# A change to a kernel

A Trainium2 kernel in Tile. Each change is traced through the code before it is run; then its result is given, and at the end why.

## The inputs

From the reference program:

~~~python
D_MODEL = 1024
BATCH = 1
SEQ = 2048
DEPTH = 1
DEC_BATCH = 1
DEC_SEQ = 512
PAST_LEN = 128
HEAD_DIM = 64
A_HEADS = 8
A_WIDTH = A_HEADS * HEAD_DIM
B_HEADS = 4
B_QK_WIDTH = 2 * B_HEADS * HEAD_DIM
B_WIDTH = B_HEADS * 2 * HEAD_DIM
D_MIX = A_WIDTH + B_WIDTH
IN_SPLITS = (A_WIDTH, A_WIDTH, A_WIDTH, A_WIDTH, B_QK_WIDTH, B_QK_WIDTH, B_WIDTH, B_WIDTH)
D_IN_PROJ = A_WIDTH * 4 + B_QK_WIDTH * 2 + B_WIDTH * 2
DILATED_PATTERNS = ((128, 1), (512, 4), (2048, 16))
BAND_BLOCK = 64
DENSE_Q_BLOCK = 128
ROPE_THETA = 500000.0
ROPE_DIM = HEAD_DIM // 4
NORM_EPS = 1e-6
MASK_VALUE = -1e30
kernel_name = "hybrid_dilated_diff_encoder"
_drawn_inputs = setup_inputs
def setup_inputs(seed: int = 0) -> dict:
    key = jax.random.key(seed)
    ks = jax.random.split(key, 16)
    f32 = jnp.float32
    return {
        "x_prompt": jax.random.normal(ks[0], (BATCH, SEQ, D_MODEL), f32),
        "x_sample": jax.random.normal(ks[1], (DEC_BATCH, DEC_SEQ, D_MODEL), f32),
        "c_prompt": jax.random.normal(ks[2], (BATCH, D_MODEL), f32),
        "c_sample": jax.random.normal(ks[3], (DEC_BATCH, D_MODEL), f32),
        "w_in": jax.random.normal(ks[4], (DEPTH, D_MODEL, D_IN_PROJ), f32) * D_MODEL ** -0.5,
        "w_out": jax.random.normal(ks[5], (DEPTH, D_MIX, D_MODEL), f32) * D_MIX ** -0.5,
        "g_pre": 1.0 + 0.02 * jax.random.normal(ks[6], (DEPTH, D_MODEL), f32),
        "g_post": 1.0 + 0.02 * jax.random.normal(ks[7], (DEPTH, D_MODEL), f32),
        "w_ada": jax.random.normal(ks[8], (DEPTH, D_MODEL, 3 * D_MODEL), f32) * (0.5 * D_MODEL ** -0.5),
        "b_ada": 0.01 * jax.random.normal(ks[9], (DEPTH, 3 * D_MODEL), f32),
        "lam_q1": 0.1 * jax.random.normal(ks[10], (DEPTH, HEAD_DIM), f32),
        "lam_k1": 0.1 * jax.random.normal(ks[11], (DEPTH, HEAD_DIM), f32),
        "lam_q2": 0.1 * jax.random.normal(ks[12], (DEPTH, HEAD_DIM), f32),
        "lam_k2": 0.1 * jax.random.normal(ks[13], (DEPTH, HEAD_DIM), f32),
        "g_sub": 1.0 + 0.02 * jax.random.normal(ks[14], (DEPTH, 2 * HEAD_DIM), f32),
    }
def setup_inputs(seed=0):
    import zlib
    import numpy as np
    out = dict(_drawn_inputs(seed))
    spreads = {}
    factors = {'g_pre': 6.734,
     'g_post': 8.0,
     'b_ada': 3.918,
     'lam_q1': 8.0,
     'lam_q2': 3.569,
     'g_sub': 8.0}
    for name, (base, spread) in spreads.items():
        noise = np.random.default_rng([zlib.crc32(name.encode()), seed]).standard_normal(out[name].shape)
        drawn = base * np.exp(spread * noise) if base else spread * noise
        out[name] = __import__('jax').numpy.asarray(drawn.astype(out[name].dtype))
    for name, factor in factors.items():
        out[name] = (out[name] * factor).astype(out[name].dtype)
    return out
~~~

## The kernel

This version passes the check below.

~~~python
import math
from contextlib import ExitStack
import concourse.bass as bass
import concourse.tile as tile
from concourse import mybir
from concourse._compat import with_exitstack
F32 = mybir.dt.float32
F32R = mybir.dt.float32r
F16 = mybir.dt.float16
BF16 = mybir.dt.bfloat16
I32 = mybir.dt.int32
AF = mybir.ActivationFunctionType
ALU = mybir.AluOpType
AX = mybir.AxisListType
PSUM = bass.MemoryType.PSUM
DRAM = bass.MemoryType.DRAM
P = 128
D = 1024
KT = 8
EPS = 1e-6
BIG = 2.0 ** 60
LN2 = math.log(2.0)
OFF = [1, 0, 0]
MCF = [2.5, 2.5]
MCA = [1, 1]
PPB, HLB, WPB, HB = 5, 4, 4, 2
AQ = 1
LEAD = [0, 0, 0, 0]
OPC = [0, 20, 24, 24, 30]
ORDER = (0, 4, 1, 5, 2, 6, 3, 7)
@with_exitstack
def hybrid_kernel(ctx, tc, x_p, x_s, w_in, w_ada, w_out, cvec, cols, lamv, gsub,
                  tab, m23, m1, ident, out_p, out_s):
    nc = tc.nc
    X = {"p": x_p, "s": x_s}
    OUT = {"p": out_p, "s": out_s}
    SQ = {r: X[r].shape[0] for r in "ps"}
    NSB = {r: SQ[r] // 512 for r in "ps"}
    TAB0 = {"p": 0, "s": SQ["p"] // P}
    RI = {"p": 0, "s": 1}
    ROWS = {r: NSB[r] > 1 for r in "ps"}
    SMAX = max(SQ.values())
    NU = len(ORDER)
    NTM = SMAX // P
    const = ctx.enter_context(tc.tile_pool(name="const", bufs=1))
    big = ctx.enter_context(tc.tile_pool(name="big", bufs=1))
    kv = ctx.enter_context(tc.tile_pool(name="kv", bufs=2))
    qp = ctx.enter_context(tc.tile_pool(name="qp", bufs=2))
    ev = ctx.enter_context(tc.tile_pool(name="ev", bufs=2))
    pp = ctx.enter_context(tc.tile_pool(name="pp", bufs=PPB))
    hl = ctx.enter_context(tc.tile_pool(name="hl", bufs=HLB))
    at = ctx.enter_context(tc.tile_pool(name="at", bufs=1))
    tn = ctx.enter_context(tc.tile_pool(name="tn", bufs=6))
    stack_wp = ctx.enter_context(ExitStack())
    wp = stack_wp.enter_context(tc.tile_pool(name="wp", bufs=WPB))
    dr = ctx.enter_context(tc.tile_pool(name="dr", bufs=1, space=DRAM))
    at_buf = at.tile([P, 12288], F16, tag="at", name="at")
    at_n = {3: 0, 2: 0}
    def at_pair(n, *dims):
        i = at_n[n]
        at_n[n] = (i + 1) % n
        w = 12288 // n // 2
        out = []
        for x in range(2):
            t = at_buf[:, (2 * i + x) * w:(2 * i + x) * w + math.prod(dims)]
            names = "abc"[:len(dims)]
            out.append(t.rearrange(f"p ({' '.join(names)}) -> p {' '.join(names)}",
                                   **dict(zip(names[1:], dims[1:]))))
        return out
    PS = {}
    def psum(sw, sc, pj, pv):
        if PS:
            PS["stack"].close()
        st = PS["stack"] = ctx.enter_context(ExitStack())
        PS["w"] = sw
        for tag, n in (("sc", sc), ("pj", pj), ("pv", pv)):
            PS[tag] = st.enter_context(tc.tile_pool(name=f"ps_{tag}{sw}", bufs=n, space=PSUM))
    def PT(shape, tag):
        return T(PS[tag], shape, F32, tag)
    psum(512, 3, 3, 2)
    uid = [0]
    def nm(s):
        uid[0] += 1
        return f"{s}_{uid[0]}"
    RARE = ("p2", "g2", "g3", "G", "E", "S", "mg", "ag")
    def T(pool, shape, dt, tag, **kw):
        if tag in RARE:
            kw = {"bufs": 2}
        return pool.tile(shape, dt, tag=tag, name=nm(tag), **kw)
    def C(shape, dt, name):
        return const.tile(shape, dt, tag=name, name=name)
    mm = nc.tensor.matmul
    act = nc.scalar.activation
    V = nc.vector
    def smul(out, in_, s):
        V.tensor_scalar_mul(out, in_, s)
    id_sb = C([P, P], F32, "id_sb")
    nc.sync.dma_start(id_sb, ident)
    cc = C([P, KT, 2], F32, "cc")
    nc.sync.dma_start(cc, cvec)
    cols_sb = C([P, 42], F32, "cols")
    nc.sync.dma_start(cols_sb, cols)
    tab_sb = C([P, tab.shape[1], 32], F32, "tab_sb")
    nc.sync.dma_start(tab_sb, tab)
    gsub_sb = C([P, 1], F32, "gsub_sb")
    nc.sync.dma_start(gsub_sb, gsub)
    lam_sb = T(hl, [P, 4, 64], F32, "hl")
    nc.sync.dma_start(lam_sb, lamv.partition_broadcast(P))
    EPS_T = EPS
    mhalf = C([P, 1], F32, "mhalf")
    nc.gpsimd.memset(mhalf, -0.5)
    h_dram = {(r, c): dr.tile([P, 2, KT, 512], F16, tag=f"h{r}{c}", name=f"h{r}{c}")
              for r in "ps" for c in range(NSB[r])}
    y_dram = {r: [dr.tile([P, KT, 512], F32, tag=f"y{r}{c}", name=f"y{r}{c}") for c in range(NSB[r])]
              for r in "ps"}
    gg_dram = dr.tile([KT, 2, P], F32, tag="gg", name="gg")
    vb = {r: [dr.tile([4, SQ[r] // 4 + 32, 256], F16, tag=f"vb{r}{i}", name=f"vb{r}{i}") for i in range(2)]
          for r in "ps"}
    lt = T(pp, [P, 64], F32, "pp")
    ld = C([P, 2], F32, "ld")
    for i in range(2):
        V.tensor_tensor_reduce(lt, lam_sb[:, 2 * i, :], lam_sb[:, 2 * i + 1, :], 1.0, 0.0,
                               ALU.mult, ALU.add, ld[:, i:i + 1])
    le = C([P, 2], F32, "le")
    act(le, ld, AF.Exp)
    lam = C([P, 1], F32, "lam")
    V.scalar_tensor_tensor(lam, le[:, 0:1], 0.8 - 0.6, le[:, 1:2], op0=ALU.add, op1=ALU.subtract)
    nlam = C([P, 1], F32, "nlam")
    smul(nlam, lam, -1.0)
    lp1 = C([P, 1], F32, "lp1")
    V.scalar_tensor_tensor(lp1, lam, 0.0, nlam, op0=ALU.add, op1=ALU.max)
    V.tensor_scalar_add(lp1, lp1, 1.0)
    sigc = C([P, 1], F32, "sigc")
    V.reciprocal(sigc, lp1)
    smul(sigc, sigc, 2.0 ** 13)
    def pow2(e_out, inv_out, src, name):
        g = T(tn, [P, 1], F32, "p2")
        V.tensor_scalar_max(g, src, 1e-30)
        V.tensor_scalar(e_out.bitcast(I32), g.bitcast(I32), 0x7F800000, None, op0=ALU.bitwise_and)
        V.tensor_scalar(inv_out.bitcast(I32), e_out.bitcast(I32), 0x7F800000, None, op0=ALU.bitwise_xor)
    one_sb = C([1, P], F32, "one_sb")
    nc.gpsimd.memset(one_sb, 1.0)
    def allmax(col, tag="pv"):
        tp = PT([P, 512], tag)
        nc.tensor.transpose(tp[0:1, 0:P], col, id_sb)
        m = T(tn, [1, 1], F32, "am1")
        V.reduce_max(m, tp[0:1, 0:P], axis=AX.X)
        bc = PT([P, 512], tag)
        mm(bc[:, 0:1], lhsT=one_sb, rhs=m, start=True, stop=True)
        return bc[:, 0:1]
    RAW = {}
    def raw_load(n):
        raw = T(big, [P, KT, 512], F32, "raw", bufs=1)
        nc.sync.dma_start(raw, w_in[ORDER[n]])
        RAW[n] = raw
    th = C([P, KT, 2], F32, "cth")
    act(th, cc, AF.Tanh, scale=0.5)
    smul(cc, cc, 0.5)
    V.scalar_tensor_tensor(cc, th, 1.0, cc, op0=ALU.add, op1=ALU.mult)
    def silu_c():
        scp = T(ev, [P, KT, 32], F32, "tk")
        nc.gpsimd.memset(scp, 0.0)
        nc.gpsimd.tensor_copy(scp[:, :, 0:2], cc)
        return scp
    def ada(ps, wa, scp, b0):
        pr = PT([P, 512], "pj")
        for half in range(2):
            for t in range(4):
                mm(pr[32 * t:32 * t + 32, :], lhsT=scp[:, 4 * half + t, :], rhs=wa[4 * half + t],
                   start=half == 0, stop=half == 1)
        md = T(hl, [P, 512], F32, "hl")
        act(md, pr, AF.Copy)
        for q in range(4):
            mm(ps[:, b0 + q, :], lhsT=md[:, q * P:(q + 1) * P], rhs=cols_sb[:, 40:42], start=True, stop=True)
    mod = C([P, 16, 2], F32, "mod")
    gs, sh, ish = {}, {}, {}
    def modulation():
        ps = PT([P, 16, 2], "pv")
        scp = silu_c()
        was = []
        for n in range(4):
            if n < 2:
                t = T(big, [P, KT, 512], F32, "h", bufs=HB)
                halves = t[:, 0:4], t[:, 4:8]
            elif n == 2:
                halves = [T(kv, [P, KT // 2, 512], F32, "K") for _ in range(2)]
            else:
                halves = [T(wp, [P, KT // 2, 512], F32, "w") for _ in range(2)]
            for h, wh in enumerate(halves):
                nc.sync.dma_start(wh, w_ada[n][:, 4 * h:4 * h + 4])
            was.append([wh[:, k, :] for wh in halves for k in range(4)])
        yield
        for n, wa in enumerate(was):
            ada(ps, wa, scp, 4 * n)
        yield
        V.tensor_tensor(mod, ps, cols_sb[:, 0:16, None].to_broadcast([P, 16, 2]), op=ALU.add)
        for r in "ps":
            i = RI[r]
            gs[r] = C([P, KT], F32, f"gs{r}")
            sh[r] = C([P, KT], F32, f"sh{r}")
            ish[r] = C([P, 1], F32, f"ish{r}")
            V.scalar_tensor_tensor(gs[r], mod[:, 8:16, i], 1.0, cols_sb[:, 24:32], op0=ALU.add, op1=ALU.mult)
            g2 = T(tn, [P, 2], F32, "g2")
            V.tensor_reduce(g2[:, 0:1], gs[r], axis=AX.X, op=ALU.max, apply_absolute_value=True)
            V.tensor_reduce(g2[:, 1:2], mod[:, 0:8, i], axis=AX.X, op=ALU.max, apply_absolute_value=True)
            G = T(tn, [P, 1], F32, "G")
            V.tensor_add(G, g2[:, 0:1], g2[:, 1:2])
            E = T(tn, [P, 1], F32, "E")
            S = T(tn, [P, 1], F32, "S")
            pow2(E, S, allmax(G, "pj"), f"h{r}")
            smul(ish[r], E, 2.0 ** -8)
            smul(S, S, 2.0 ** 7)
            smul(sh[r], mod[:, 0:8, i], S)
            smul(gs[r], gs[r], S)
    gcol = C([P, KT, 2], F32, "gcol")
    def gate_half(n):
        wa = T(big, [P, KT, 512], F32, "raw", bufs=1)
        nc.sync.dma_start(wa, w_ada[4 + n])
        yield 0.0
        ps = PT([P, 4, 2], "pv")
        ada(ps, [wa[:, k, :] for k in range(KT)], silu_c(), 0)
        yield 2.5
        f = slice(4 * n, 4 * n + 4)
        V.tensor_tensor(gcol[:, f], ps, cols_sb[:, 16 + 4 * n:20 + 4 * n, None].to_broadcast([P, 4, 2]), op=ALU.add)
        V.tensor_tensor(gcol[:, f], gcol[:, f], cols_sb[:, 32 + 4 * n:36 + 4 * n, None].to_broadcast([P, 4, 2]),
                        op=ALU.mult)
        yield 0.0
        if n == 1:
            gT = PT([16, P], "pv")
            nc.tensor.transpose(gT, gcol.rearrange("p k r -> p (k r)"), id_sb)
            gs16 = T(ev, [16, P], F32, "o")
            act(gs16, gT, AF.Copy)
            nc.sync.dma_start(gg_dram.rearrange("k r i -> (k r) i"), gs16)
        yield 0.0
    isw = C([P, 8], F32, "isw")
    W = {}
    WS = {}
    def raw_scale(n):
        g, raw = ORDER[n], RAW[n]
        mg = T(tn, [P, 8], F32, "mg")
        for q in range(KT):
            V.tensor_reduce(mg[:, q:q + 1], raw[:, q, :], axis=AX.X, op=ALU.max, apply_absolute_value=True)
            yield 0.0
        ag = T(tn, [P, 1], F32, "ag")
        V.reduce_max(ag, mg, axis=AX.X)
        E = T(tn, [P, 1], F32, "E")
        S = C([P, 1], F32, f"wS{g}")
        pow2(E, S, allmax(ag), f"w{g}")
        smul(isw[:, g:g + 1], E, 2.0 ** -13)
        smul(S, S, 2.0 ** 12)
        WS[n] = S
        yield 0.0
    def raw_split(n, i):
        g, raw, S = ORDER[n], RAW[n], WS[n]
        w = T(wp, [P, KT, 2, 256], F16, "w")
        W[g, ("wqg", "wkv")[i]] = w
        for q in range(4):
            src = raw[:, 2 * q:2 * q + 2, 256 * i:256 * i + 256]
            dst = w[:, 2 * q:2 * q + 2]
            act(dst[:, :, 0, :], src, AF.Copy, scale=S)
            V.scalar_tensor_tensor(dst[:, :, 1, :], src, S, dst[:, :, 0, :], op0=ALU.mult, op1=ALU.subtract)
            yield 0.0
    U = {}
    def unit_scalars(r, g):
        u = {}
        s = T(tn, [P, 8], F32, "us", bufs=3)
        iS = s[:, 0:1]
        V.tensor_mul(iS, ish[r], isw[:, g:g + 1])
        u["nsc"] = s[:, 1:2]
        V.tensor_scalar(s[:, 1:2], iS, iS, -(2.0 ** 35), op0=ALU.mult, op1=ALU.mult)
        V.tensor_scalar_min(s[:, 1:2], s[:, 1:2], -(2.0 ** -60))
        u["sc"] = s[:, 2:3]
        smul(s[:, 2:3], s[:, 1:2], -1.0)
        u["hg"] = s[:, 3:4]
        smul(s[:, 3:4], iS, 0.5)
        if g >= 4:
            kap = s[:, 4:5]
            V.tensor_scalar(kap, lp1, iS, 2.0 ** 5, op0=ALU.mult, op1=ALU.mult)
            u["k2"] = s[:, 5:6]
            V.tensor_scalar(s[:, 5:6], kap, kap, 1.0 / 128, op0=ALU.mult, op1=ALU.mult)
            u["kb"] = s[:, 6:7]
            V.tensor_scalar(s[:, 6:7], kap, s[:, 3:4], 1.0 - (0.8 - 0.6), op0=ALU.mult, op1=ALU.mult)
        else:
            u["ca"] = s[:, 4:5]
            V.tensor_scalar(s[:, 4:5], iS, s[:, 3:4], 2.0 ** 4, op0=ALU.mult, op1=ALU.mult)
            rs = s[:, 5:6]
            V.reciprocal(rs, s[:, 2:3])
            smul(s[:, 1:2], s[:, 1:2], 2.0 * LN2)
            m0, m9 = (0, 992) if r == "p" else (480 - 32 * (SQ[r] // P - 1), 480 + SQ[r] // 4)
            mk = T(qp, [P, m9 - m0 + 768], BF16, "mask" + r, bufs=1)
            for src, dst in ((m23[:, m0:m9], mk[:, 0:m9 - m0]), (m1.rearrange("p a b -> p (a b)"), mk[:, m9 - m0:])):
                t = T(pp, [P, 1024], F32, "pp")[:, 0:src.shape[1]]
                nc.sync.dma_start(t, src)
                V.tensor_scalar(dst, t, rs, 0.5, op0=ALU.mult, op1=ALU.mult)
            u["m23"], u["m0"] = mk[:, 0:m9 - m0], m0
            u["m1"] = mk[:, m9 - m0:].rearrange("p (a b) -> p a b", a=3)
        U[r, g].update(u)
    HT = {}
    def rsqrt_mean(ss, scale):
        v = T(tn, [P, 1], F32, "rv")
        V.tensor_scalar(v, ss, scale, EPS, op0=ALU.mult, op1=ALU.add)
        o = T(tn, [P, 1], F32, "ro")
        nc.gpsimd.tensor_tensor(o, v, mhalf, op=ALU.pow)
        return o
    def spill_h(r, c):
        nc.sync.dma_start(h_dram[r, c], HT[r, c])
    def load_h(r, c):
        hT = T(big, [P, 2, KT, 512], F16, "h", bufs=HB)
        for q in range(4):
            nc.sync.dma_start(hT[:, q // 2, 4 * (q % 2):4 * (q % 2) + 4, :],
                              h_dram[r, c][:, q // 2, 4 * (q % 2):4 * (q % 2) + 4, :])
        HT[r, c] = hT
    def norm_x(r, c):
        xv = X[r].rearrange("(c p j) d -> c p j d", p=P, j=4)
        xs = []
        for j in range(4):
            xt = T(pp, [P, D], F32, "pp")
            nc.sync.dma_start(xt, xv[c, :, j, :])
            ss = T(tn, [P, 1], F32, "ss")
            jk = T(hl, [P, D], BF16, "hl")
            act(jk, xt, AF.Square, accum_out=ss)
            smul(xt, xt, rsqrt_mean(ss, 1.0 / D))
            xs.append(xt)
            yield 0.05
        XN[r, c] = xs
    XN = {}
    def make_h(r, c):
        yield from norm_x(r, c)
        xs = XN[r, c]
        hT = T(big, [P, 2, KT, 512], F16, "h", bufs=HB)
        HT[r, c] = hT
        for k in range(KT):
            tp = PT([P, 4, P], "sc")
            for j in range(4):
                nc.tensor.transpose(tp[:, j, :], xs[j][:, k * P:(k + 1) * P], id_sb)
            yield 0.7
            h32 = T(hl, [P, 512], F32, "hl")
            act(h32, tp, AF.Identity, scale=gs[r][:, k:k + 1], bias=sh[r][:, k:k + 1])
            V.tensor_copy(hT[:, 0, k, :], h32)
            V.tensor_sub(hT[:, 1, k, :], h32, hT[:, 0, k, :])
            yield 0.05
        spill_h(r, c)
    def first_h(r):
        for _ in norm_x(r, 0):
            pass
        xs = XN[r, 0]
        xT = [T(kv, [P, 4, 512], F32, "V") for _ in range(2)]
        for j in range(4):
            for h in range(2):
                tp = PT([P, 4, P], "sc")
                for k in range(4):
                    nc.tensor.transpose(tp[:, k, :], xs[j][:, (4 * h + k) * P:(4 * h + k + 1) * P], id_sb)
                act(xT[h][:, :, j * P:(j + 1) * P], tp, AF.Copy)
        yield
        hT = T(big, [P, 2, KT, 512], F16, "h", bufs=HB)
        HT[r, 0] = hT
        for k in range(KT):
            xk = xT[k // 4][:, k % 4, :]
            act(hT[:, 0, k, :], xk, AF.Identity, scale=gs[r][:, k:k + 1], bias=sh[r][:, k:k + 1])
            V.tensor_scalar(xk, xk, gs[r][:, k:k + 1], sh[r][:, k:k + 1], op0=ALU.mult, op1=ALU.add)
            V.tensor_sub(hT[:, 1, k, :], xk, hT[:, 0, k, :])
        spill_h(r, 0)
        yield
    TERMS = ((0, 0), (0, 1), (1, 0))
    def rope(q32, t0):
        x = q32[:, :, :, 0:16]
        cs = tab_sb[:, t0:t0 + 2, None, 0:16].to_broadcast([P, 2, 2, 16])
        sn = tab_sb[:, t0:t0 + 2, None, 16:24].to_broadcast([P, 2, 2, 8])
        sp = tab_sb[:, t0:t0 + 2, None, 24:32].to_broadcast([P, 2, 2, 8])
        t1 = T(ev, [P, 2, 2, 16], F32, "rp1")
        t2 = T(ev, [P, 2, 2, 16], F32, "rp2")
        nc.gpsimd.tensor_mul(t1, x, cs)
        nc.gpsimd.tensor_mul(t2[:, :, :, 0:8], x[:, :, :, 8:16], sn)
        nc.gpsimd.tensor_mul(t2[:, :, :, 8:16], x[:, :, :, 0:8], sp)
        nc.gpsimd.tensor_add(x, t1, t2)
    def kv_proj(r, g, c):
        w = W[g, "wkv"]
        u = U[r, g]
        hT = HT[r, c]
        isB = g >= 4
        for pr in range(2):
            ps = PT([P, 2, 256], "pj")
            for jj in range(2):
                j = 2 * pr + jj
                for k in range(KT):
                    for i, (a, b) in enumerate(TERMS):
                        mm(ps[:, jj, :], lhsT=hT[:, a, k, j * P:(j + 1) * P], rhs=w[:, k, b, :],
                           start=(k == 0 and i == 0), stop=(k == KT - 1 and i == 2))
                    if k % 2:
                        yield 0.66
            t0 = 4 * c + 2 * pr
            k32 = T(ev, [P, 2, 2, 64], F32, "q32")
            act(k32.rearrange("p a b d -> p a (b d)"), ps[:, :, 0:128], AF.Copy, scale=2.0 ** -19)
            Vt = u["V"][:, t0:t0 + 2, :]
            if isB:
                vh, vl = Vt[:, :, 0:128], Vt[:, :, 128:256]
                pv = ps[:, :, 128:256]
            else:
                v4 = Vt.rearrange("p t (m a b) -> p (t m) a b", m=2, b=64)
                vh, vl = v4[:, :, 0, :], v4[:, :, 1, :]
                pv = ps[:, :, 128:256].rearrange("p t (m b) -> p t m b", b=64)
            act(vh, pv, AF.Copy, scale=2.0 ** -18)
            V.scalar_tensor_tensor(vl, pv, 2.0 ** -18, vh, op0=ALU.mult, op1=ALU.subtract)
            rope(k32, TAB0[r] + t0)
            tk = T(ev, [P, 512], F16, "tk")
            if isB:
                t4 = tk.rearrange("p (t m s d) -> p t m s d", t=2, m=2, s=2)
                x = c % 2 if ROWS[r] else 0
                act(t4[:, :, :, x, :], k32, AF.Copy)
                V.tensor_sub(t4[:, :, :, 1 - x, :], k32, t4[:, :, :, x, :])
                nc.sync.dma_start_transpose(
                    out=u["K"][:, t0:t0 + 2, :, :].rearrange("p t m k -> p (t m) k"), in_=tk)
            else:
                t4 = tk.rearrange("p (m t s d) -> p t m s d", t=2, m=2, s=2)
                act(t4[:, :, :, 0, :], k32, AF.Copy)
                V.tensor_sub(t4[:, :, :, 1, :], k32, t4[:, :, :, 0, :])
                for m in range(2):
                    nc.sync.dma_start_transpose(
                        out=u["K"][:, m, 2 * pr:2 * pr + 2, 16 + P * c:16 + P * (c + 1)],
                        in_=tk[:, 256 * m:256 * m + 256])
                nc.sync.dma_start(
                    u["vb"][2 * pr:2 * pr + 2, 16 + P * c:16 + P * (c + 1), :].rearrange("t p d -> p t d"), Vt)
            yield 0.05
    def new_unit(r, g):
        S = SQ[r]
        Cc = S // 4
        u = U[r, g] = {}
        x = "" if r == "p" else r
        kt = T(kv, [P, 2 * S + 256], F16, "K" + x, bufs=2)
        if g >= 4:
            u["K"] = kt[:, :2 * S].rearrange("p (t m k) -> p t m k", m=2, k=P)
        else:
            u["K"] = kt.rearrange("p (m j i) -> p m j i", m=2, j=4)
            nc.gpsimd.memset(u["K"][:, :, :, 0:16], 0.0)
            nc.gpsimd.memset(u["K"][:, :, :, 16 + Cc:32 + Cc], 0.0)
            u["vb"] = vb[r][g % 2]
        u["V"] = T(kv, [P, S // P, 256], F16, "V" + x, bufs=2)
    def load_v1(r, g, c):
        v1 = T(kv, [P, 5, 256], F16, "V1", bufs=2)
        u = U[r, g]
        for j in range(4):
            nc.sync.dma_start(
                v1[32 * j:32 * j + 32, :, :],
                u["vb"][j, 128 * c:128 * c + 160, :].rearrange("(w u) d -> u w d", u=32))
        u["V1", c] = v1
    def qg_proj(r, g, c):
        w = W[g, "wqg"]
        u = U[r, g]
        hT = HT[r, c]
        Qc = T(qp, [P, 4, 2, 2, P], F16, "Qc", bufs=2)
        for pr in range(2):
            ps = PT([P, 2, 256], "pj")
            for jj in range(2):
                j = 2 * pr + jj
                for k in range(KT):
                    for i, (a, b) in enumerate(TERMS):
                        mm(ps[:, jj, 0:128], lhsT=hT[:, a, k, j * P:(j + 1) * P], rhs=w[:, k, b, 0:128],
                           start=(k == 0 and i == 0), stop=(k == KT - 1 and i == 2))
                    if k % 4 == 3:
                        yield 0.7
            t0 = 4 * c + 2 * pr
            q32 = T(ev, [P, 2, 2, 64], F32, "q32")
            act(q32.rearrange("p a b d -> p a (b d)"), ps[:, :, 0:128], AF.Copy,
                scale=2.0 ** -19 * (1.0 if g >= 4 else 0.5 / LN2))
            rope(q32, TAB0[r] + t0)
            tq = T(ev, [P, 4, 4, 64], F16, "tq")
            qv = q32.rearrange("p t m d -> p (t m) d")
            hs, l0, l1 = (slice(0, 2), 2, 3) if g >= 4 and ROWS[r] else (slice(0, 4, 3), 1, 2)
            act(tq[:, :, hs, :], qv[:, :, None, :].to_broadcast([P, 4, 2, 64]), AF.Copy)
            V.tensor_sub(tq[:, :, l0, :], qv, tq[:, :, 0, :])
            V.tensor_copy(tq[:, :, l1, :], tq[:, :, l0, :])
            nc.sync.dma_start_transpose(
                out=Qc[:, 2 * pr:2 * pr + 2].rearrange("p t m s k -> p (t m s) k"),
                in_=tq.rearrange("p a b d -> p (a b d)"))
            yield 0.05
        ps = PT([P, 512], "pj")
        for k in range(KT):
            for i, (a, b) in enumerate(TERMS):
                mm(ps, lhsT=w[:, k, b, 128:256], rhs=hT[:, a, k, :],
                   start=(k == 0 and i == 0), stop=(k == KT - 1 and i == 2))
            yield 0.65
        th = T(qp, [P, 512], F32, "sg", bufs=3)
        act(th, ps, AF.Tanh, scale=u["hg"])
        V.scalar_tensor_tensor(th, th, 1.0, ps, op0=ALU.add, op1=ALU.mult)
        u["Q", c], u["sg", c] = Qc, th
        yield 0.05
    yam = C([P, sum(NSB.values()), 8], F32, "yam")
    y_made = {}
    def y_out(r, g, c, y):
        V.tensor_reduce(yam[:, c + (r == "s") * NSB["p"], g:g + 1], y, axis=AX.X, op=ALU.max,
                        apply_absolute_value=True)
        nc.sync.dma_start(y_dram[r][c][:, g, :], y)
        y_made[r, c] = y_made.get((r, c), 0) + 1
    class ItemB:
        def __init__(self, r, g, c, j, st):
            self.a = r, g, c, j, st
        def front(self):
            r, g, c, j, st = self.a
            u = U[r, g]
            S = SQ[r]
            HW = min(1024, S)
            NH = S // HW
            K = u["K"]
            Qc = u["Q", c]
            Z = T(tn, [P, 4], F32, "Z")
            pt = {}
            for m in range(2):
                nb = T(tn, [P, 2], F32, "nb")
                pss = []
                for hf in range(NH):
                    ps = PT([P, PS["w"]], "sc")
                    pss.append(ps)
                    for n in range(HW // 512):
                        t = hf * 8 + n * 4
                        mm(ps[:, n * 512:(n + 1) * 512], lhsT=Qc[:, j, m, 0, :], rhs=K[:, t:t + 4, m, :],
                           start=True, stop=False)
                    for n in range(HW // 512):
                        t = hf * 8 + n * 4
                        x = slice(64 * n, 64 * n + 64) if ROWS[r] else slice(0, P)
                        mm(ps[:, n * 512:(n + 1) * 512], lhsT=Qc[x, j, m, 1, :], rhs=K[x, t:t + 4, m, :],
                           start=False, stop=True)
                    V.tensor_scalar(ps[:, :HW], ps[:, :HW], u["nsc"], nb[:, 0:1] if hf else 3e38,
                                    op0=ALU.mult, op1=ALU.min, accum_out=nb[:, hf:hf + 1])
                    yield 0.43 * (HW // 512)
                if m == 0:
                    yield "mid"
                for hf in range(NH):
                    pt[m, hf] = T(pp, [P, 1024], F32, "pp")
                    act(pt[m, hf][:, :HW], pss[hf][:, :HW], AF.Exp, scale=-1.0, bias=nb[:, NH - 1:NH],
                        accum_out=Z[:, 2 * m + hf:2 * m + hf + 1])
            yield "late"
            rz = T(tn, [P, 4], F32, "rz")
            if NH == 2:
                zs = T(tn, [P, 2], F32, "zs")
                V.tensor_add(zs, Z[:, 0::2], Z[:, 1::2])
            else:
                zs = Z[:, 0::2]
            V.reciprocal(rz[:, 0:2], zs)
            V.tensor_scalar(rz[:, 2:3], zs[:, 0:1], rz[:, 1:2], nlam, op0=ALU.mult, op1=ALU.mult)
            nc.gpsimd.tensor_tensor(rz[:, 3:4], rz[:, 0:1], sigc, op=ALU.mult)
            self.ah, self.al = at_pair(3, S // P, P)
            self.lo = []
            for hf in range(NH):
                a = pt[1, hf][:, :HW]
                V.scalar_tensor_tensor(a, a, rz[:, 2:3], pt[0, hf][:, :HW], op0=ALU.mult, op1=ALU.add)
                hi = T(hl, [P, 1024], F16, "hl")
                act(hi[:, :HW], a, AF.Copy, scale=rz[:, 3:4])
                nc.sync.dma_start_transpose(out=self.ah[:, hf * 8:hf * 8 + HW // P, :], in_=hi[:, :HW])
                self.lo.append((a, hi[:, :HW], rz[:, 3:4]))
        def tail1(self):
            HW = min(1024, SQ[self.a[0]])
            for hf, (a, hi, sg) in enumerate(self.lo):
                lo = T(hl, [P, 1024], F16, "hl")
                V.scalar_tensor_tensor(lo[:, :HW], a, sg, hi, op0=ALU.mult, op1=ALU.subtract)
                nc.sync.dma_start_transpose(out=self.al[:, hf * 8:hf * 8 + HW // P, :], in_=lo[:, :HW])
            yield 0.0
        def tail2(self):
            r, g, c, j, st = self.a
            u = U[r, g]
            NT = SQ[r] // P
            Vv = u["V"]
            po = PT([P, 512], "pv")
            for i, (a, b) in enumerate(((self.ah, 0), (self.ah, 1), (self.al, 0))):
                for k in range(NT):
                    mm(po[:, :128], lhsT=a[:, k, :], rhs=Vv[:, k, 128 * b:128 * b + 128],
                       start=(k == 0 and i == 0), stop=(k == NT - 1 and i == 2))
                    if k % 4 == 3:
                        yield 0.23
            self.o = T(ev, [P, P], F32, "o")
            jk = T(ev, [P, P], BF16, "ojk", bufs=1)
            ss = T(tn, [P, 1], F32, "ss")
            act(jk, po[:, :128], AF.Square, accum_out=ss)
            act(self.o, po[:, :128], AF.Copy)
            v = T(tn, [P, 1], F32, "rv")
            nc.gpsimd.tensor_scalar(v, ss, u["k2"], EPS_T, op0=ALU.mult, op1=ALU.add)
            self.rst = T(tn, [P, 1], F32, "ro")
            nc.gpsimd.tensor_tensor(self.rst, v, mhalf, op=ALU.pow)
            nc.gpsimd.tensor_tensor(self.rst, self.rst, u["kb"], op=ALU.mult)
            yield 0.05
        def tail3(self):
            r, g, c, j, st = self.a
            u = U[r, g]
            act(self.o, self.o, AF.Copy, scale=self.rst)
            pt_ = PT([P, 512], "pv")
            nc.tensor.transpose(pt_[:, :128], self.o, id_sb)
            yield 0.1
            if "yt" not in st:
                st["yt"] = T(qp, [P, 4, P], F32, "yt")
            V.scalar_tensor_tensor(st["yt"][:, j, :], pt_[:, :128], gsub_sb, u["sg", c][:, j * P:(j + 1) * P],
                                   op0=ALU.mult, op1=ALU.mult)
            if j == 3:
                y_out(r, g, c, st["yt"].rearrange("p a b -> p (a b)"))
    def krange(r, c):
        k0, k1 = max(0, c - 2), min(SQ[r] // 512, c + 3)
        return k0, k1 - k0
    class ItemA:
        def __init__(self, r, g, c, h, bb, st):
            self.a = r, g, c, h, bb, st
        def front(self):
            r, g, c, h, bb, st = self.a
            u = U[r, g]
            S = SQ[r]
            k0, nk = krange(r, c)
            Cc = P * nk
            NA = Cc + 256
            o = 0 if NA <= 512 else 512 - Cc
            m1 = slice(o + Cc, o + NA)
            NB = S // P
            b = 4 * c + bb
            K = u["K"]
            Qc = u["Q", c]
            ps = PT([P, PS["w"]], "sc")
            for s in range(2):
                for j in range(4):
                    mm(ps[32 * j:32 * j + 32, o:o + Cc], lhsT=Qc[:, j, h, s, 32 * bb:32 * bb + 32],
                       rhs=K[:, h, j, 16 + P * k0:16 + P * k0 + Cc], start=s == 0, stop=s == 1)
            yield 0.53 * Cc / 512
            kw = K[:, h, :, 32 * b:32 * b + 64].rearrange("p j (w u) -> p w j u", w=2)
            for s in range(2):
                for j in range(4):
                    mm(ps[32 * j:32 * j + 32, m1], lhsT=Qc[:, j, h, s, 32 * bb:32 * bb + 32], rhs=kw,
                       start=s == 0, stop=s == 1)
            yield 0.22
            sb = self.sb = T(pp, [P, 1024], F32, "pp")
            nb = T(tn, [P, 2], F32, "nb")
            mo = 480 - 32 * b + P * k0 - u["m0"]
            V.tensor_tensor_reduce(sb[:, :Cc], ps[:, o:o + Cc], u["m23"][:, mo:mo + Cc],
                                   u["nsc"], 3e38, ALU.add, ALU.min, nb[:, 0:1])
            V.tensor_tensor_reduce(sb[:, Cc:NA], ps[:, m1],
                                   u["m1"][:, 0 if b == 0 else 2 if b == NB - 1 else 1, :],
                                   u["nsc"], nb[:, 0:1], ALU.add, ALU.min, nb[:, 1:2])
            yield "mid"
            self.Z = Z = T(tn, [P, 4], F32, "Z")
            act(sb[:, :NA], sb[:, :NA], AF.Exp, scale=-1.0, bias=nb[:, 1:2], accum_out=Z[:, 0:1])
            yield "late"
        def tail1(self):
            r, g, c, h, bb, st = self.a
            Cc = P * krange(r, c)[1]
            NA = Cc + 256
            sb, Z = self.sb, self.Z
            if ("ah", h) not in st:
                st["ah", h], st["al", h] = at_pair(2, 4, Cc // P + 2, P)
            smul(Z[:, 1:2], Z[:, 0:1], 2.0 ** -14)
            rz = Z[:, 2:3]
            V.reciprocal(rz, Z[:, 1:2])
            hi = T(hl, [P, 1024], F16, "hl")
            act(hi[:, :NA], sb[:, :NA], AF.Copy, scale=rz)
            lo = T(hl, [P, 1024], F16, "hl")
            V.scalar_tensor_tensor(lo[:, :NA], sb[:, :NA], rz, hi[:, :NA], op0=ALU.mult, op1=ALU.subtract)
            nc.sync.dma_start_transpose(out=st["ah", h][:, bb], in_=hi[:, :NA])
            nc.sync.dma_start_transpose(out=st["al", h][:, bb], in_=lo[:, :NA])
            yield 0.0
        def tail2(self):
            r, g, c, h, bb, st = self.a
            if bb != 3:
                return
            u = U[r, g]
            k0, NKC = krange(r, c)
            Vv, V1 = u["V"], u["V1", c]
            ah, al = st["ah", h], st["al", h]
            po = PT([P, 512], "pv")
            pj = po.rearrange("p (j b i) -> p j b i", j=4, b=4)
            for j in range(4):
                for kc in range(NKC):
                    for i, a in enumerate((ah, al)):
                        mm(pj[:, j], lhsT=Vv[:, 4 * (k0 + kc) + j, 128 * h:128 * h + 128],
                           rhs=a[:, :, kc, 32 * j:32 * j + 32], start=(j == 0 and kc == 0 and i == 0), stop=False)
                yield 0.11 * NKC
            for bb in range(4):
                for w in range(2):
                    for i, a in enumerate((ah, al)):
                        mm(pj[:, :, bb, :], lhsT=V1[:, bb + w, 128 * h:128 * h + 128],
                           rhs=a[:, bb, NKC + w, :], start=False, stop=(bb == 3 and w == 1 and i == 1))
            yield 0.9
            m = slice(64 * h, 64 * h + 64)
            x = slice(64 - 64 * h, 128 - 64 * h)
            if h == 0:
                st["tsb"] = T(qp, [P, 512], F32, "yt")
            tsb = st["tsb"]
            act(tsb[m, :], po[x, :], AF.Copy, scale=u["ca"][x])
            V.scalar_tensor_tensor(tsb[m, :], po[m, :], u["ca"][m], tsb[m, :], op0=ALU.mult, op1=ALU.add)
        def tail3(self):
            r, g, c, h, bb, st = self.a
            if h == 1 and bb == 3:
                u = U[r, g]
                V.tensor_mul(st["tsb"], st["tsb"], u["sg", c])
                y_out(r, g, c, st["tsb"])
            yield 0.0
    def items(r, g, c):
        st = {}
        if g >= 4:
            return [ItemB(r, g, c, j, st) for j in range(4)]
        return [ItemA(r, g, c, h, bb, st) for h in range(2) for bb in range(4)]
    PIPE = []
    def run_items(its):
        for it in its:
            p1 = PIPE[-1] if PIPE else None
            p2 = PIPE[-2] if len(PIPE) > 1 else None
            front = it.front() if it else iter(("mid", "late"))
            for x in front:
                if x == "mid":
                    if p2:
                        yield from p2.tail2()
                    if isinstance(p2, ItemA):
                        yield from p2.tail3()
                    if p1:
                        yield from p1.tail1()
                elif x == "late":
                    if isinstance(p2, ItemB):
                        yield from p2.tail3()
                else:
                    yield x
            PIPE.append(it)
    WO = {}
    wo = {}
    def wo_scale():
        mg = T(tn, [P, 8], F32, "mg")
        for q in range(4):
            raw = T(wp, [P, 2, D], F32, "w")
            nc.sync.dma_start(raw, w_out[:, 2 * q:2 * q + 2, :])
            for i in range(2):
                V.tensor_reduce(mg[:, 2 * q + i:2 * q + i + 1], raw[:, i, :], axis=AX.X, op=ALU.max,
                                apply_absolute_value=True)
                yield 0.0
        ag = T(tn, [P, 1], F32, "ag")
        V.reduce_max(ag, mg, axis=AX.X)
        E = T(tn, [P, 1], F32, "E")
        wo["S"] = C([P, 1], F32, "woS")
        wo["i"] = C([P, 1], F32, "woi")
        pow2(E, wo["S"], allmax(ag), "wo")
        smul(wo["i"], E, 2.0 ** -13 * 2.0 ** -13)
        smul(wo["S"], wo["S"], 2.0 ** 12)
        yield 0.0
    def load_wo(n):
        if n == 0:
            t = T(big, [P, KT, 2, 512], F16, "raw", bufs=1)
            hi, lo = t[:, :, 0, :], t[:, :, 1, :]
        else:
            hi, lo = [T(kv, [P, KT, 512], F16, tag) for tag in "KV"]
        for q in range(2):
            raw = T(wp, [P, 4, 512], F32, "w")
            nc.sync.dma_start(raw, w_out[:, 4 * q:4 * q + 4, 512 * n:512 * n + 512])
            for k in range(4):
                act(hi[:, 4 * q + k, :], raw[:, k, :], AF.Copy, scale=wo["S"])
                V.scalar_tensor_tensor(lo[:, 4 * q + k, :], raw[:, k, :], wo["S"], hi[:, 4 * q + k, :],
                                       op0=ALU.mult, op1=ALU.subtract)
                yield 0.0
        WO[n] = [(hi[:, k, :], lo[:, k, :]) for k in range(KT)]
    GG = {}
    def load_gg():
        gt = T(wp, [P, 2, D], F32, "w")
        for r in "ps":
            GG[r] = gt[:, RI[r], :]
            nc.sync.dma_start(GG[r].rearrange("p (k i) -> p k i", k=KT),
                              gg_dram[:, RI[r], :].partition_broadcast(P))
    xv = {r: X[r].rearrange("(c p j) d -> c p j d", p=P, j=4) for r in "ps"}
    ov = {r: OUT[r].rearrange("(c p j) d -> c p j d", p=P, j=4) for r in "ps"}
    YS = {}
    def y_scale(r, c):
        ag = T(tn, [P, 1], F32, "ag")
        V.reduce_max(ag, yam[:, c + (r == "s") * NSB["p"], :], axis=AX.X)
        s = T(tn, [P, 4], F32, "ys")
        pow2(s[:, 0:1], s[:, 1:2], allmax(ag), "y")
        V.tensor_scalar(s[:, 0:1], s[:, 0:1], wo["i"], None, op0=ALU.mult)
        smul(s[:, 1:2], s[:, 1:2], 2.0 ** 12)
        V.tensor_scalar(s[:, 2:3], s[:, 0:1], s[:, 0:1], 1.0 / D, op0=ALU.mult, op1=ALU.mult)
        YS[r, c] = s
    def y_first(r, c, j):
        if j == 0:
            y_scale(r, c)
        s = YS[r, c]
        t = T(wp, [P, 8 * D], mybir.dt.uint8, "w")
        y32 = t[:, 0:4 * D].bitcast(F32)
        yh, yl = t[:, 4 * D:6 * D].bitcast(F16), t[:, 6 * D:8 * D].bitcast(F16)
        nc.sync.dma_start(y32.rearrange("p (k i) -> p k i", k=KT), y_dram[r][c][:, :, P * j:P * j + P])
        act(yh, y32, AF.Copy, scale=s[:, 1:2])
        V.scalar_tensor_tensor(yl, y32, s[:, 1:2], yh, op0=ALU.mult, op1=ALU.subtract)
        return yh.rearrange("p (k i) -> p k i", k=KT), yl.rearrange("p (k i) -> p k i", k=KT)
    def out_proj(tiles):
        nxt = None
        for n, (r, c, j) in enumerate(tiles):
            while nxt is None:
                if y_made[r, c] == NU:
                    nxt = y_first(r, c, j)
                else:
                    yield 0.65
            yh, yl = nxt
            nxt = None
            s = YS[r, c]
            xt = T(pp, [P, D], F32, "pp")
            nc.sync.dma_start(xt, xv[r][c, :, j, :])
            ps = PT([P, PS["w"]], "sc")
            for h in range(2):
                for k in range(KT):
                    wh, wl = WO[h][k]
                    for i, (a, b) in enumerate(((yh, wh), (yh, wl), (yl, wh))):
                        mm(ps[:, 512 * h:512 * h + 512], lhsT=a[:, k, :], rhs=b,
                           start=(k == 0 and i == 0), stop=(k == KT - 1 and i == 2))
                    yield 0.65
                    if nxt is None and n + 1 < len(tiles) and y_made[tiles[n + 1][:2]] == NU:
                        nxt = y_first(*tiles[n + 1])
            jk = T(pp, [P, D], F32, "pp")
            ss = T(tn, [P, 1], F32, "ss")
            act(jk, ps, AF.Square, accum_out=ss)
            v = T(tn, [P, 1], F32, "rv")
            V.tensor_scalar(v, ss, s[:, 2:3], EPS, op0=ALU.mult, op1=ALU.add)
            o = T(tn, [P, 1], F32, "ro")
            nc.gpsimd.tensor_tensor(o, v, mhalf, op=ALU.pow)
            nc.gpsimd.tensor_tensor(o, o, s[:, 0:1], op=ALU.mult)
            V.scalar_tensor_tensor(jk, ps, o, GG[r], op0=ALU.mult, op1=ALU.mult)
            V.tensor_add(jk, jk, xt)
            nc.sync.dma_start(ov[r][c, :, j, :], jk)
            yield 0.1
    def run(gen):
        for _ in gen:
            pass
    def chain(*gens):
        for g in gens:
            yield from g
    def call(f, *a):
        f(*a)
        yield 0.0
    def weave(a, b, off=OFF[1]):
        for x in a:
            yield x
            with tc.high_priority(offset=off):
                x = next(b, 0.0)
            yield x
        while True:
            with tc.high_priority(offset=off):
                x = next(b, None)
            if x is None:
                return
            yield x
    def interleave(main, mcost, fill, fcost, lead=0):
        m = f = 0.0
        done = False
        while True:
            with tc.high_priority(offset=OFF[0]):
                cst = next(main, None)
            if cst is None:
                break
            m += cst
            while not done and f / fcost < (m - lead) / mcost:
                try:
                    f += next(fill)
                except StopIteration:
                    done = True
        if not done:
            run(fill)
    assert NSB["s"] == 1
    SBS = [("p", c) for c in range(NSB["p"])] + [("s", 0)]
    NS = len(SBS)
    outp = out_proj([(r, c, j) for r, c in SBS for j in range(4)])
    def upto(gen, cost):
        while cost > 0:
            x = next(gen, None)
            if x is None:
                return
            cost -= x
            yield x
    g0 = ORDER[0]
    h0 = first_h("p")
    next(h0)
    md = modulation()
    next(md)
    raw_load(0)
    run(raw_scale(0))
    run(md)
    for i in (1, 0):
        run(raw_split(0, i))
    next(h0)
    for r in "ps":
        new_unit(r, g0)
        unit_scalars(r, g0)
    zt = T(ev, [16, 4, 256], F16, "tq")
    nc.gpsimd.memset(zt, 0.0)
    for r in "ps":
        for i in range(2):
            Cc = SQ[r] // 4
            nc.sync.dma_start(vb[r][i][:, 0:16, :].rearrange("j p d -> p j d"), zt)
            nc.sync.dma_start(vb[r][i][:, 16 + Cc:32 + Cc, :].rearrange("j p d -> p j d"), zt)
    raw_load(1)
    prev = ("p", 0)
    for n, (r, c) in enumerate(SBS):
        work = [kv_proj(r, g0, c)]
        if n == 0:
            work.append(qg_proj(r, g0, c))
        if n == 2:
            work.append(raw_scale(1))
        if n == 3:
            work += [raw_split(1, 1), raw_split(1, 0)]
        if n + 1 < NS:
            interleave(make_h(*SBS[n + 1]), 6.4, chain(*work), 11 * len(work))
        else:
            run(chain(*work))
    if g0 < 4:
        load_v1("p", g0, 0)
    load_h(*SBS[1])
    psum(1024, 3, 1, 1)
    for n, g in enumerate(ORDER):
        g2 = ORDER[n + 1] if n + 1 < NU else None
        for i, (r, c) in enumerate(SBS):
            fl, fc = [], 0.01
            side = iter(())
            if n + 1 < NU or i + 2 < NS:
                load_h(*SBS[(i + 2) % NS])
            if i == 0 and n + 2 < NU:
                raw_load(n + 2)
            if n + 2 < NU:
                if i == 1:
                    side = raw_scale(n + 2)
                elif i == 2:
                    side = raw_split(n + 2, 1)
                elif i == 4:
                    side = raw_split(n + 2, 0)
            elif n + 2 == NU:
                if i < 2:
                    side = gate_half(i)
                elif i == 2:
                    side = wo_scale()
                elif i == 3:
                    side = load_wo(0)
            elif i == 0:
                side = chain(load_wo(1), call(load_gg))
            if i == 0:
                at_n[3] = 0
            if i == 0 and g2 is not None:
                for x in "ps":
                    new_unit(x, g2)
            r2, c2 = SBS[(i + 1) % NS]
            if i + 1 < NS:
                fl.append(qg_proj(r2, g, c2))
                fc += 11
                if g < 4:
                    fl.append(call(load_v1, r2, g, c2))
            if g2 is not None:
                fl.append(kv_proj(r2, g2, c2))
                fc += 11
                if i + 1 == NS:
                    for x in "ps":
                        fl.insert(0, call(unit_scalars, x, g2))
                    fl.append(qg_proj(r2, g2, c2))
                    fc += 11
                    if g2 < 4:
                        fl.append(call(load_v1, r2, g2, c2))
            if g2 is None and i >= 1:
                fl.append(upto(outp, OPC[i]))
                fc += OPC[i]
            main = run_items(items(r, g, c) + ([None, None] if n + 1 == NU and i + 1 == NS else []))
            if g >= 4:
                mc = MCF[r == "p"] * 4 * (1.55 * SQ[r] / 512 + 0.15)
            else:
                mc = MCA[r == "p"] * 8 * (0.53 * SQ[r] / 2048 + 0.22) + 2 * (0.11 * SQ[r] / 128 + 0.9)
            interleave(main, mc, weave(chain(*fl), side), fc, LEAD[2 * (r == "p") + (g < 4)])
    run(outp)
_ARGS = ("x_p", "x_s", "w_in", "w_ada", "w_out", "cvec", "cols", "lamv", "gsub",
         "tab", "m23", "m1", "ident")
def _tables(sizes):
    import numpy as np
    half = 8
    f32 = np.float32
    inv = np.power(f32(500000.0), -np.arange(half, dtype=f32) / f32(half)).astype(f32)
    tabs = []
    for S in sizes:
        pos = np.arange(S).astype(f32)
        ang = pos[:, None] * inv[None, :]
        cos, sin = np.cos(ang).astype(f32), np.sin(ang).astype(f32)
        t = np.concatenate([cos, cos, -sin, sin], axis=1)
        tabs.append(t.reshape(S // 512, 128, 4, 32).transpose(1, 0, 2, 3).reshape(128, S // 128, 32))
    tab = np.concatenate(tabs, axis=1)
    p = np.arange(128)
    i = (p % 32)[:, None]
    j = (p // 32)[:, None]
    d = np.arange(992)[None, :] - 480 - i
    cnt = (np.abs(d) <= 64).astype(int) + ((d % 4 == 0) & (np.abs(d) <= 256)).astype(int)
    m23 = np.where(cnt == 2, 1.0, np.where(cnt == 1, 0.0, -BIG)).astype(f32)
    q = np.arange(256)[None, :]
    w, jk, u = q // 128, (q // 32) % 4, q % 32
    rel = 4 * (32 * w - 16 + u - i) + jk - j
    ok = np.abs(rel) <= 64
    first = ok & ~((w == 0) & (u < 16))
    lastm = ok & ~((w == 1) & (u >= 16))
    m1 = np.stack([np.where(m, 0.0, -BIG) for m in (first, ok, lastm)], axis=1).astype(f32)
    return dict(tab=tab, m23=m23, m1=m1, ident=np.eye(128, dtype=f32))
def _layout(inputs):
    import numpy as np
    a = {k: np.asarray(v) for k, v in inputs.items()}
    o = {}
    o["x_p"], o["x_s"] = a["x_prompt"][0], a["x_sample"][0]
    w = a["w_in"][0]
    blocks = []
    for g in range(8):
        base, i = (0, g) if g < 4 else (2048, g - 4)
        q, k, v, gt = (w[:, base + 512 * n + 128 * i: base + 512 * n + 128 * i + 128] for n in range(4))
        blocks.append(np.concatenate([q, gt, k, v], axis=1))
    o["w_in"] = np.stack(blocks).reshape(8, 8, 128, 512).transpose(0, 2, 1, 3)
    o["w_ada"] = a["w_ada"][0].reshape(8, 128, 6, 512).transpose(2, 1, 0, 3)
    o["w_out"] = a["w_out"][0].reshape(8, 128, 1024).transpose(1, 0, 2)
    c = np.stack([a["c_prompt"][0], a["c_sample"][0]], axis=-1)
    o["cvec"] = c.reshape(8, 128, 2).transpose(1, 0, 2)
    o["cols"] = np.concatenate([a["b_ada"][0], a["g_pre"][0], a["g_post"][0]]).reshape(40, 128).T
    sel = np.tile(np.eye(32, 2, dtype=np.float32), (4, 1))
    o["cols"] = np.concatenate([o["cols"], sel], axis=1)
    o["lamv"] = np.concatenate([a["lam_q1"], a["lam_k1"], a["lam_q2"], a["lam_k2"]])
    o["gsub"] = a["g_sub"][0].reshape(128, 1)
    o.update(_tables((o["x_p"].shape[0], o["x_s"].shape[0])))
    return {k: np.ascontiguousarray(o[k]) for k in _ARGS}
def kernel(**inputs):
    import concourse.bacc as _bacc
    import concourse.tile as _tile
    from concourse.bass_utils import run_bass_kernel_spmd as _run
    nc = _bacc.Bacc("TRN2", target_bir_lowering=False, num_devices=1, dynamic_dma_scratch_size=1024)
    arrays, args = {}, []
    lay = _layout(inputs)
    for name in _ARGS:
        arr = lay[name]
        arrays[f"in_{name}_dram"] = arr
        args.append(nc.dram_tensor(f"in_{name}_dram", arr.shape, mybir.dt.from_np(arr.dtype),
                                   kind="ExternalInput").ap())
    for i, name in enumerate(("x_p", "x_s")):
        args.append(nc.dram_tensor(f"out_{i}_dram", lay[name].shape, F32, kind="ExternalOutput").ap())
    with _tile.TileContext(nc, schedule_with_timeline_sim=True) as tc:
        hybrid_kernel(tc, *args)
    r = _run(nc, [arrays], core_ids=[0])
    return (r.results[0]["out_0_dram"][None], r.results[0]["out_1_dram"][None])
~~~

## The check

Each version is built for the chip and then run in the instruction-level simulator with its race detector on. The run must end, and the outputs must be finite and agree with the reference within bounds. A version can fail by a data race, a semaphore race, a deadlock, NaN or inf, wrong values, a read of memory that it has not written, or a refusal by the build. The simulator fills memory that was never written with NaN and refuses most reads of bytes that still belong to an earlier tile. Tile gives a tile its slot at its first write; tiles of one tag take their slots in the order in which the code first writes them, while other ready work may be reordered; a deadlock over slots is found when the kernel is built.

## Change 1, to the kernel above

~~~diff
--- before.py
+++ after.py
@@ -789,26 +789,28 @@
             s = YS[r, c]
             xt = T(pp, [P, D], F32, "pp")
             nc.sync.dma_start(xt, xv[r][c, :, j, :])
-            ps = PT([P, PS["w"]], "sc")
+            jk = T(pp, [P, D], F32, "pp")
+            ss = T(tn, [P, 2], F32, "ss2")
             for h in range(2):
+                ps = PT([P, 512], "pj")
                 for k in range(KT):
                     wh, wl = WO[h][k]
                     for i, (a, b) in enumerate(((yh, wh), (yh, wl), (yl, wh))):
-                        mm(ps[:, 512 * h:512 * h + 512], lhsT=a[:, k, :], rhs=b,
+                        mm(ps, lhsT=a[:, k, :], rhs=b,
                            start=(k == 0 and i == 0), stop=(k == KT - 1 and i == 2))
                     yield 0.65
                     if nxt is None and n + 1 < len(tiles) and y_made[tiles[n + 1][:2]] == NU:
                         nxt = y_first(*tiles[n + 1])
-            jk = T(pp, [P, D], F32, "pp")
-            ss = T(tn, [P, 1], F32, "ss")
-            act(jk, ps, AF.Square, accum_out=ss)
+                sq = T(hl, [P, 512], F32, "hl")
+                act(sq, ps, AF.Square, accum_out=ss[:, h:h + 1])
+                V.tensor_mul(jk[:, 512 * h:512 * h + 512], ps, GG[r][:, 512 * h:512 * h + 512])
             v = T(tn, [P, 1], F32, "rv")
-            V.tensor_scalar(v, ss, s[:, 2:3], EPS, op0=ALU.mult, op1=ALU.add)
+            V.tensor_add(v, ss[:, 0:1], ss[:, 1:2])
+            V.tensor_scalar(v, v, s[:, 2:3], EPS, op0=ALU.mult, op1=ALU.add)
             o = T(tn, [P, 1], F32, "ro")
             nc.gpsimd.tensor_tensor(o, v, mhalf, op=ALU.pow)
             nc.gpsimd.tensor_tensor(o, o, s[:, 0:1], op=ALU.mult)
-            V.scalar_tensor_tensor(jk, ps, o, GG[r], op0=ALU.mult, op1=ALU.mult)
-            V.tensor_add(jk, jk, xt)
+            V.scalar_tensor_tensor(jk, jk, o, xt, op0=ALU.mult, op1=ALU.add)
             nc.sync.dma_start(ov[r][c, :, j, :], jk)
             yield 0.1
     def run(gen):
@@ -953,6 +955,10 @@
             else:
                 mc = MCA[r == "p"] * 8 * (0.53 * SQ[r] / 2048 + 0.22) + 2 * (0.11 * SQ[r] / 128 + 0.9)
             interleave(main, mc, weave(chain(*fl), side), fc, LEAD[2 * (r == "p") + (g < 4)])
+    for x in outp:
+        if x == 0.1:
+            break
+    psum(512, 1, 5, 2)
     run(outp)
 _ARGS = ("x_p", "x_s", "w_in", "w_ada", "w_out", "cvec", "cols", "lamv", "gsub",
          "tab", "m23", "m1", "ident")
~~~

### Trace

1. The hunks, in order.
- Hunk 1a: the [P, 1024] tile of tag "sc" in `out_proj` goes. `jk` (pool `pp`, tag "pp") is now created before the matmuls. `ss` becomes [P, 2] under a new tag "ss2" in `tn`.
- Hunk 1b: each half `h` takes `ps = PT([P, 512], "pj")`, one bank, and the matmuls write all of `ps`.
- Hunk 1c: after each half, a Square into a new `sq` (tag "hl") with `accum_out=ss[:, h:h + 1]`, and a VectorE product `ps * GG[r][:, half]` into `jk[:, half]`.
- Hunk 1d: `v = ss[:,0] + ss[:,1]`, then scale and epsilon in place. The final step is `jk = jk * o + xt`.
- Hunk 2: after the main loop, `outp` is advanced to its next yield of 0.1, then `psum(512, 1, 5, 2)` closes the PSUM pools and opens new ones, then `run(outp)`.

2. Arithmetic. The old result is `(ps * o) * GG + xt`. The new one is `(ps * GG) * o + xt`, equal up to rounding. The sum of squares over 1024 columns equals the two 512-column sums added. Column mapping: `WO[h]` holds columns `512*n` onward for `n = h`, and `GG[r]` is [P, 1024] in natural column order, so `GG[r][:, 512*h:512*h+512]` matches. On magnitude, `yh` and `wh` are fp16 with products summed over 1024 terms, so `ps` stays under about 2^42 even at the fp16 maximum. Its square and its product with the gate are far inside fp32. The values hold.

3. Operand legality. `V.tensor_mul` has one PSUM input (`ps`) and one SBUF input. The Trainium skill, "PSUM — Partial Sum Buffer", allows VectorE one PSUM tensor input and limits a matmul output to one 2 KiB bank; `ps` is 512 fp32, exactly one bank. `V.scalar_tensor_tensor(jk, jk, o, xt)` has all SBUF operands starting at partition 0. ScalarE and VectorE both read the same bank of `ps`. That page warns that two readers of one bank collide, but both accesses go through one Tile tile, and Tile serializes same-bank pairs of two engines within a tensor. Each half's first matmul has `start=True` on its own tile, so no stale written-bits are used.

4. Written before read. `ss[:, 0:1]` is written at h=0 and `ss[:, 1:2]` at h=1, both before `V.tensor_add`. `jk[:, 0:512]` and `jk[:, 512:1024]` are both written before the final instruction reads the whole tile. `GG` is now read earlier within a tile, but `load_gg` is traced at n=7, i=0, and `outp` first advances at i=1. No read precedes its writer.

5. Space. `sq` is 2048 bytes, the same as the existing [P, 1024] F16 tiles of tag "hl", so that tag does not grow. Tag "ss2" adds 6 small slots in `tn`. The growth is small. PSUM during the loop is unchanged: 3×2 + 1 + 1 = 8 banks. After the switch, the pools are 1 + 5 + 2, with no tile over one bank, so at most 8.

6. Does tag "pj", with one slot under `psum(1024, 3, 1, 1)`, now have two holders open at once? `outp` runs only when `g2 is None`, that is n=7 (g=7, ItemB). There `fl` holds `qg_proj(r2, g, c2)` first (i=1..3), then `upto(outp, OPC[i])`, joined by `chain`, so they run one after the other. `kv_proj` is absent, and `allmax` in `y_scale` uses tag "pv". The question is where `upto` suspends `outp`, because a half left open at the end of step i would hold the slot while step i+1's `qg_proj` asks for it. If that happened, the `qg_proj` matmuls would be first written before the suspended half is finished.

7. Counting the yields. A tile yields 16 × 0.65 + 0.1 = 10.5. Waiting yields cost 0.65 each and depend on `y_made`. Chunk c finishes in `tail3` of item j=3, which runs at "late" of the second item of step c+1.
- i=1, budget 20: `y_made["p", 0]` is 7 until the second item of this step. The fill starts with `qg_proj` (costs per step: 2×(4×0.7+0.05) + 8×0.65 + 0.05 = 10.95, in line with the constant 11). `fc` = 31.01 and `mc` = 2.5×4×(6.2+0.15) = 63.5. One ItemB yields 4×0.86 in front plus 12×0.23+0.05+0.1 in tails, about 6.35, so m reaches about 25.4 in total and about 12.7 after two items. The fill target is then 31×12.7/63.5 = 6.2, still inside `qg_proj`. So `outp` starts after `y_made` has reached 8, with no waiting yields.
- The budget of 20 then covers tile 0 (10.5) and leaves 9.5. That takes 15 yields of 0.65 (14 give 9.1, 15 give 9.75). `outp` suspends in tile 1 after yield 15, which is h=1, k=6.

8. At that suspension the h=1 `ps` of tile 1 holds the only "pj" slot. Its k=7 matmuls, the Square and `tensor_mul` are not yet traced. Step i=2 begins with `qg_proj("p", 7, 3)`, whose `ps = PT([P, 2, 256], "pj")` is first written in the trace before `outp` resumes. The slot it needs is released only after the k=7 matmuls and both readers of tile 1.

9. Is this a cycle? The k=7 matmuls of tile 1 depend on `yh`, `yl`, `WO[1]` and earlier matmuls, not on `qg_proj`. Tile may reorder ready work, so they can be scheduled ahead. The reader `tensor_mul` needs `jk`, which has held its slot since h=0. The reader Square writes a new `sq` of tag "hl", and tiles of one tag are first written in code order. This `sq` is traced after all of `qg_proj("p",7,3)`, therefore after the `hi`/`lo` tiles of the items traced meanwhile in step 2 (items of chunk 2). Those items use `Qc` of chunk 2, made at i=1, and slots of "sc", "pv", "pp", "hl", none waiting on "pj". With `fc` = 35.01, `qg_proj` ends at m ≈ 10.95×63.5/35 = 19.9, inside step 2, so no chunk 3 item precedes `sq`. Tag "pp" has 5 slots, with `xt` and `jk` holding 2 while an ItemB needs 4 `pt` tiles: `pt[0,0]`, `pt[0,1]`, `pt[1,0]`, `pt[1,1]`.

10. The "pp" count decides. In the passing code a suspended tile holds only `xt`, so 1 + 4 = 5 fits. Now `jk` is written at h=0, so a tile suspended in h=1 holds 2, and 2 + 4 = 6. In `front`, `pt[0,0]` is released only after `V.scalar_tensor_tensor(a, a, rz[:, 2:3], pt[0, hf])`, which needs `rz`, which needs all four `Z` columns, so all four `pt` tiles must be live together. The fourth waits for `xt` or `jk` of tile 1 to be freed. That needs `o`, which needs `ss[:, 1:2]` from the Square into `sq`. That `sq` is first written after the `hi` tiles of step 2's first item in tag "hl" order, and those `hi` need `rz`, which needs the fourth `pt`. The cycle closes: fourth `pt` → `jk`/`xt` release → Square into `sq` → earlier `hi` → `rz` → fourth `pt`. The previous item's `pt` tiles only add holders.

11. Hunk 2. The loop stops on the literal 0.1, at a tile's end, so no `ps` is open when the pools close. `PT` looks up `PS` on each call, so later tiles use the new pools. Nothing fails here.

12. Forecast. Values, operands and first writes hold. The slot cycle of step 10 follows from the trace order and the tag order, whatever the schedule, and a deadlock over slots is found at the build. It is met before any run. The version should fail as a deadlock.

Verdict before the run: it deadlocks (chance of passing: 12 in 100).

### Result

The version deadlocked.

~~~text
DeadlockException: Deadlock detected!
Tile pj_3948_26923 (needed by I-26924, InstMatmult from kernel.py::457) is waiting for a slot of tag 'pj' of pool 'ps_pj1024' (bufs=1); all of that tag's slots are held by pj_3942_26887.
Tile pp_3969_27088 (needed by I-27089, InstActivation from kernel.py::529) is waiting for a slot of tag 'pp' of pool 'pp' (bufs=5); all of that tag's slots are held by pp_3936_26851, pp_3937_26853, pp_3958_27043, pp_3959_27045, pp_3968_27086.
Tile sc_3995_27245 (needed by I-27246, InstMatmult from kernel.py::515) is waiting for a slot of tag 'sc' of pool 'ps_sc1024' (bufs=3); all of that tag's slots are held by sc_3967_27080, sc_3977_27110, sc_3978_27128.
Tile w_4077_27652 (needed by I-27653, InstDMACopy from kernel.py::775) is waiting for a slot of tag 'w' of pool 'wp' (bufs=4); all of that tag's slots are held by w_3186_21688, w_3801_26082, w_3940_26859, w_4042_27493.
If the tiles on a line above must be live at the same time, raise bufs= for their tag or give some of them another tag.
  line 1029, in kernel: with _tile.TileContext(nc, schedule_with_timeline_sim=True) as tc:
~~~

## Trying a fix

Step 10 found it: pp_3969 waits while five slots are held, pp_3936 and pp_3937 by the suspended tile's `xt` and `jk`; the pj line is step 8's. `xt` is needed only by the final add, so loading it after both halves leaves one holder across yields.

~~~diff
--- before.py
+++ after.py
@@ -788,6 +788,4 @@
             nxt = None
             s = YS[r, c]
-            xt = T(pp, [P, D], F32, "pp")
-            nc.sync.dma_start(xt, xv[r][c, :, j, :])
             jk = T(pp, [P, D], F32, "pp")
             ss = T(tn, [P, 2], F32, "ss2")
@@ -805,4 +803,6 @@
                 act(sq, ps, AF.Square, accum_out=ss[:, h:h + 1])
                 V.tensor_mul(jk[:, 512 * h:512 * h + 512], ps, GG[r][:, 512 * h:512 * h + 512])
+            xt = T(pp, [P, D], F32, "pp")
+            nc.sync.dma_start(xt, xv[r][c, :, j, :])
             v = T(tn, [P, 1], F32, "rv")
             V.tensor_add(v, ss[:, 0:1], ss[:, 1:2])
~~~

A suspended tile now holds at most `jk`, so with four `pt` tiles exactly five slots are used. `xt` may wait for `pt[0, hf]`, whose release needs only `rz`; no yield separates `xt` from its reader. The open "pj" slot remains, but its Square waits only on `hi` and `lo` tiles of items whose Q exists. Remaining risks are a slot order miscounted here, the reopened PSUM pools and the six small "ss2" slots in a nearly full SBUF. Chance of passing: 85 in 100.

The patched version passed the check.

The run confirms that one "pp" holder fewer ends the deadlock, with the one-slot "pj" use kept; hunk 2 was not tested alone, and the patched version was not run on a chip. The patch cures the fault. It gives up loading `xt` before the matmuls. "its Square waits only on `hi` and `lo` tiles" is false: the Square also waits for its k=7 matmuls.

## Why change 1 failed

All tiles of a tag that must be live together have to fit in `bufs`, and those of a suspended generator count among them where their release waits on work that itself needs the missing slot; this follows from the check's rule that a tile takes its slot at its first write, in code order within a tag. Before the change `jk` was first written after all matmuls, with no yield before its last use, so a suspended tile held only `xt`: 1 + 4 = 5.

On a chip. The build stops while the instructions are being ordered, so no program exists and nothing reaches a chip.

The trace in hindsight. Step 10 decided it: 2 + 4 = 6 tiles against five "pp" slots, bound together by the need of `rz` for all four `Z` columns.

Step 7 holds too: 10.5 + 15×0.65 = 20.25 passes the budget of 20, which leaves `outp` suspended at h=1, k=6. Step 9 holds in 10.95×63.5/35.01 = 19.9.

The doubt of steps 6, 8 and 9 is settled: the patched version keeps the one-slot "pj" use and passes, so the "pj" wait is not an independent fault. The link through `sq` and `hi` rests on the tag-order rule; the message names no "hl" tile.

To carry over. When a change moves a tile's first write ahead of a `yield` in an interleaved generator, find where the generator can suspend, add the tiles it holds there to the peak that the other stream needs live together under the same tag, and compare with `bufs`. If the sum is larger, follow what the release of the held tiles waits for: it is a deadlock only if that leads back to the missing slot, as it does here for "pp" through `sq`, `hi` and `rz`, while the one-slot "pj" use of the patched version only waits.
